# A change to a kernel

A Trainium2 kernel in Tile. Each change is traced through the code before it is run; then its result is given, and at the end why.

## The inputs

From the reference program:

~~~python
D_MODEL = 1024
BATCH = 1
SEQ = 2048
DEPTH = 1
CHUNK = 64
Q_BLOCK = 128
EPS = 1e-6
DA_HEADS = 4
DA_HEAD_DIM = 64
DA_V_DIM = 2 * DA_HEAD_DIM
DA_WIDTH = DA_HEADS * DA_V_DIM
ALIBI_MAX = 8.0
RET_HEADS = 4
RET_QK_DIM = 64
RET_V_DIM = 128
RET_WIDTH = RET_HEADS * RET_V_DIM
MIX_WIDTH = DA_WIDTH + RET_WIDTH
DA_Q_COLS = DA_HEADS * 2 * DA_HEAD_DIM
DA_K_COLS = DA_HEADS * 2 * DA_HEAD_DIM
DA_V_COLS = DA_WIDTH
RET_Q_COLS = RET_HEADS * RET_QK_DIM
RET_K_COLS = RET_HEADS * RET_QK_DIM
RET_V_COLS = RET_WIDTH
RET_G_COLS = RET_WIDTH
IN_COLS = DA_Q_COLS + DA_K_COLS + DA_V_COLS + RET_Q_COLS + RET_K_COLS + RET_V_COLS + RET_G_COLS
MOE_GROUPS = 4
MOE_EXPERTS_PER_GROUP = 8
MOE_EXPERTS = MOE_GROUPS * MOE_EXPERTS_PER_GROUP
MOE_TOP_K = 2
MOE_HIDDEN = 512
MOE_BLOCK = 128
kernel_name = "hybrid_diffattn_retention_hmoe"
_drawn_inputs = setup_inputs
def setup_inputs(seed: int = 0) -> dict:
    key = jax.random.key(seed)
    ks = jax.random.split(key, 20)
    f32 = jnp.float32
    L, D = DEPTH, D_MODEL
    def nrm(k, shape, scale):
        return jax.random.normal(k, shape, f32) * scale
    return {
        "x": nrm(ks[0], (BATCH, SEQ, D), 1.0),
        "attn_norm_g": 1.0 + nrm(ks[1], (L, D), 0.02),
        "w_in": nrm(ks[2], (L, D, IN_COLS), D ** -0.5),
        "da_lambda_q1": nrm(ks[3], (L, DA_HEAD_DIM), 0.1),
        "da_lambda_k1": nrm(ks[4], (L, DA_HEAD_DIM), 0.1),
        "da_lambda_q2": nrm(ks[5], (L, DA_HEAD_DIM), 0.1),
        "da_lambda_k2": nrm(ks[6], (L, DA_HEAD_DIM), 0.1),
        "da_subln_g": 1.0 + nrm(ks[7], (L, DA_V_DIM), 0.02),
        "w_out": nrm(ks[8], (L, MIX_WIDTH, D), MIX_WIDTH ** -0.5),
        "ffn_norm_g": 1.0 + nrm(ks[9], (L, D), 0.02),
        "router_group_w": nrm(ks[10], (L, D, MOE_GROUPS), D ** -0.5),
        "router_group_b": nrm(ks[11], (L, MOE_GROUPS), 0.01),
        "router_expert_w": nrm(ks[12], (L, D, MOE_EXPERTS), D ** -0.5),
        "router_expert_b": nrm(ks[13], (L, MOE_EXPERTS), 0.01),
        "expert_w_gate": nrm(ks[14], (L, MOE_EXPERTS, D, MOE_HIDDEN), D ** -0.5),
        "expert_w_up": nrm(ks[15], (L, MOE_EXPERTS, D, MOE_HIDDEN), D ** -0.5),
        "expert_w_down": nrm(ks[16], (L, MOE_EXPERTS, MOE_HIDDEN, D), MOE_HIDDEN ** -0.5),
        "final_norm_g": 1.0 + nrm(ks[17], (D,), 0.02),
    }
def setup_inputs(seed=0):
    import zlib
    import numpy as np
    out = dict(_drawn_inputs(seed))
    spreads = {}
    factors = {'da_lambda_q2': 141.296,
     'router_group_b': 19.145,
     'router_expert_b': 12.387,
     'final_norm_g': 23.808,
     'da_subln_g': 2.772,
     'ffn_norm_g': 3.469}
    for name, (base, spread) in spreads.items():
        noise = np.random.default_rng([zlib.crc32(name.encode()), seed]).standard_normal(out[name].shape)
        drawn = base * np.exp(spread * noise) if base else spread * noise
        out[name] = __import__('jax').numpy.asarray(drawn.astype(out[name].dtype))
    for name, factor in factors.items():
        out[name] = (out[name] * factor).astype(out[name].dtype)
    return out
~~~

## The kernel

This version passes the check below. Parts that the changes do not touch are left out, as marked.

~~~python
import functools
import math
from contextlib import ExitStack
import concourse.bass as bass
import concourse.tile as tile
from concourse import mybir
from concourse._compat import with_exitstack
from concourse.masks import make_identity
F32 = mybir.dt.float32
F32R = mybir.dt.float32r
BF = mybir.dt.bfloat16
I32 = mybir.dt.int32
U32 = mybir.dt.uint32
AF = mybir.ActivationFunctionType
OP = mybir.AluOpType
# ... lines 16 to 18 left out
D = 1024
NB = T // 128
KT = D // 128
# ... lines 22 to 25 left out
    for _ in range(3):
# ... lines 27 to 35 left out
    return bass.AP(tensor=ap.tensor, offset=ap.offset, ap=[[0, 128], [1, n]])
class K:
    pass
def split_psum(nc, hi, lo, ps, scale=None):
    if scale is None:
        nc.scalar.activation(hi, ps, AF.Copy)
        return nc.vector.tensor_sub(lo, ps, hi.bitcast(F32))
    else:
        nc.scalar.activation(hi, ps, AF.Copy, scale=scale)
        nc.vector.scalar_tensor_tensor(lo, ps, scale, hi.bitcast(F32), op0=OP.mult, op1=OP.subtract)
# ... lines 46 to 60 left out
class Proj:
# ... lines 62 to 71 left out
        self.slot = [None, pool("slot1", 1)]
        self.upper = ExitStack()
        self.slot[0] = self.upper.enter_context(k.tc.tile_pool(name="slot0", bufs=1, side="right", reuse_waits="tile"))
# ... lines 75 to 102 left out
        xt = self.stg.tile([128, D], F32, name="st", tag="st")
        self.k.nc.sync.dma_start(xt, self.k.x[b * 128:(b + 1) * 128, :])
        self.xs[b] = xt
    def load_w(self):
# ... lines 107 to 111 left out
        if c in (0, 1, 3):
            src = k.w_in[:, c * 512 + i * 128:c * 512 + (i + 1) * 128]
        else:
            src = k.w_in[i * 256:(i + 1) * 256, c * 512:(c + 1) * 512]
        src = src.rearrange("(t p) n -> p t n", p=128)
# ... lines 117 to 119 left out
    def split_w(self, u):
        nc = self.k.nc
        while self.nsplit < len(self.pieces):
# ... lines 123 to 126 left out
            hi = self.wsp.tile([128, 1024], F32R, name="whi")
            lo = self.wsp.tile([128, 1024], F32R, name="wlo")
# ... lines 129 to 134 left out
    def norm_x(self, b):
# ... lines 136 to 142 left out
        ss = sm.tile([128, 1], F32, name="ss")
# ... lines 144 to 151 left out
        for half in range(2):
            ps = self.pst.tile([128, 4, 128], F32, name="pt")
# ... lines 154 to 159 left out
    def colT(self, u, c, ct, g):
        k, nc = self.k, self.k.nc
        ps = self.psa.tile([128, 512], F32, name="pa")
# ... lines 163 to 167 left out
        if c == 3:
            st = self.stg.tile([128, 512], F32, name="st", tag="st")
# ... lines 170 to 172 left out
        st = self.stg.tile([128, 2, 512], F32R, name="st", tag="st")
# ... lines 174 to 180 left out
    def rows(self, u, c, b):
        k, nc = self.k, self.k.nc
        g, o = b // 4, (b % 4) * 128
        ps = self.psa.tile([128, 512], F32, name="pa")
        for t in range(KT):
            wh, wl = self.W[self.need[u][t // 2]]
            mm3(nc, ps, self.XH[g][:, t, o:o + 128], self.XL[g][:, t, o:o + 128], wh[:, t % 2], wl[:, t % 2], t == 0, t == KT - 1)
            yield 0.64
        bs = slice(b * 128, (b + 1) * 128)
        if c == 2:
            st = self.stg.tile([128, 2, 512], F32R, name="st", tag="st")
            split_psum(nc, st[:, 0], st[:, 1], ps)
            for i in range(2):
                nc.sync.dma_start(k.VS[i, bs, :], st[:, i, :].bitcast(F32))
        else:
            st = self.stg.tile([128, 512], F32, name="st", tag="st")
            nc.scalar.activation(st, ps, AF.Copy)
            nc.sync.dma_start((k.VR if c == 4 else k.GR)[bs, :], st)
# ... lines 199 to 250 left out
def att_head(k, s, h):
# ... lines 252 to 256 left out
    tab = k.dist
# ... lines 258 to 278 left out
    ss = k.bsm.tile([128, nq], F32, name="ss")
# ... lines 280 to 292 left out
        ps = []
# ... lines 294 to 319 left out
    def values(j):
# ... lines 321 to 323 left out
        def turn(t0):
            pt = k.pT.tile([128, 2, 256], F32, name="pT")
# ... lines 326 to 355 left out
        pt = k.pT.tile([128, 2, 256], F32, name="pT")
# ... lines 357 to 363 left out
    def finish(b0, b1):
# ... lines 365 to 374 left out
        rows = slice(g0 * 512 + b0 * 128, g0 * 512 + b1 * 128)
# ... lines 376 to 378 left out
        for _ in lv:
# ... lines 380 to 395 left out
def retention(k):
    nc, tc = k.nc, k.tc
    V, G = nc.vector, nc.gpsimd
# ... lines 399 to 408 left out
    def prepare(n):
        X = K()
        X.rows = ts = slice(n * 256, n * 256 + 256)
        X.kt = k.br.tile([128, 2, 256], F32, name="kt")
        for i in range(2):
            nc.sync.dma_start(X.kt[:, i], k.RT[2 + i][:, ts])
        X.q = [qz[pr, n % 2] for pr in range(2)]
# ... lines 416 to 418 left out
        X.vr = k.br.tile([128, 2, 512], F32, name="vr")
# ... lines 420 to 422 left out
        X.vd = k.br.tile([128, 2, 4, 128], F32, name="vd")
        G.tensor_mul(X.vd, X.vr.rearrange("p b (h e) -> p b h e", h=4),
                     k.vdec[:, None, :, None].to_broadcast([128, 2, 4, 128]))
        X.qd = []
# ... lines 427 to 431 left out
        X.th = k.br.tile([128, 2, 512], F32, name="th")
        nc.scalar.activation(X.th, gr, AF.Tanh, scale=0.5)
        V.scalar_tensor_tensor(X.th, X.th, 1.0, gr, op0=OP.add, op1=OP.mult)
        X.O = k.br.tile([128, 2, 4, 128], F32, name="O")
        X.ss = k.br.tile([128, 2, 4], F32, name="ss4")
# ... lines 437 to 450 left out
    st = [inner(nxt, 0, pr) for pr in range(2)]
    yield 1.2
    for b in range(NB):
        if b % 2 == 0:
            X = nxt
            nxt = prepare(b // 2 + 1) if b + 2 < NB else None
            vr, O, ss = X.vr, X.O, X.ss
        bb = b % 2
        st2 = []
        for pr in range(2):
# ... lines 461 to 473 left out
            for s in range(2):
                junk = k.br.tile([128, 128], F32, name="junk")
                nc.scalar.activation(junk, po[:, s * 128:(s + 1) * 128], AF.Square,
                                     accum_out=ss[:, bb, 2 * pr + s:2 * pr + s + 1])
# ... lines 478 to 482 left out
        st = st2
# ... lines 484 to 578 left out
        nc.scalar.activation(rd, rel, AF.Exp, scale=LGAM[hd])
# ... lines 580 to 584 left out
class OutProj:
    def __init__(self, k, ctx, outer):
# ... lines 587 to 589 left out
        self.bm = k.bm = outer.enter_context(k.tc.tile_pool(name="bm", bufs=7, side="right", reuse_waits="tile"))
# ... lines 591 to 595 left out
        k.ffg = k.rs.tile([128, D], F32, name="ffg")
# ... lines 597 to 613 left out
    def tile(self, name, shape, dt):
        if self.big:
            return self.bm.tile(shape, dt, name=name, tag=name, bufs={"ht": HB, "xT": XB}.get(name, 2))
        return self.bm.tile(shape, dt, name=name, tag="m4")
    def load(self, t):
# ... lines 619 to 621 left out
        hi = self.bw.tile([128, D], F32R, name="woh")
        lo = self.bw.tile([128, D], F32R, name="wol")
# ... lines 624 to 626 left out
    def mx(self, b):
        mx = self.tile("mx", [128, D], F32)
        self.k.nc.sync.dma_start(mx, self.k.MIX[b * 128:(b + 1) * 128, :])
        return mx
    def rows(self, b):
        ht = self.tile("ht", [128, D], F32)
        self.k.nc.sync.dma_start(ht, self.k.x[b * 128:(b + 1) * 128, :])
        return ht
    def mix(self, mx):
# ... lines 636 to 638 left out
        for q in range(2):
            pt = self.pT.tile([128, 512], F32, name="pF")
# ... lines 641 to 646 left out
    def half(self, half, m, ht):
# ... lines 648 to 654 left out
        nc.vector.tensor_add(ht[:, hs], ht[:, hs], ph)
    def blocks(self, at):
        n = 0
        for c in self.steps(at):
# ... lines 659 to 665 left out
    def steps(self, at):
# ... lines 667 to 670 left out
        prev = m = mx = ht = None
        for b in range(NB):
            while b >= k.ready or b == LAST - 1 and not k.att_done:
                yield 0
            if b == LAST:
                if prev:
                    todo = yield from self.router(*prev)
                    if todo:
                        self.logits(prev[0], prev[2], todo)
                    prev = None
                self.widen_all()
            if self.big and b >= min(at):
                self.sides.append(at.pop(min(at))())
            bs = slice(b * 128, (b + 1) * 128)
            if m is None:
                m = yield from self.mix(mx or self.mx(b))
            mx = self.mx(b + 1) if b + 1 < NB and b + 1 < k.ready else None
            if ht is None:
                ht = self.rows(b)
            hn = self.rows(b + 1) if HB == 3 and self.big and b + 1 < NB else None
            nxt = (yield from self.mix(mx)) if self.big and mx is not None else None
            yield from self.half(0, m, ht)
            todo = (yield from self.router(*prev)) if prev else None
            if b == NB - 1:
                self.sides.append(at[NB]())
            for i, w in enumerate(self.half(1, m, ht)):
                if i == LGA and todo:
                    self.logits(prev[0], prev[2], todo)
# ... lines 699 to 719 stand in the diff
        return r
    def scale(self, ht):
        k, nc = self.k, self.k.nc
        xn = self.tile("xn", [128, D], F32)
        ss = k.rs.tile([128, 1], F32, name="ssr", bufs=2)
        v = k.rs.tile([128, 1], F32, name="vr_", bufs=2)
        r = k.rs.tile([128, 1], F32, name="rr_", bufs=3)
        t_ = k.rs.tile([128, 1], F32, name="tr_", bufs=2)
        nc.scalar.activation(xn, ht, AF.Square, accum_out=ss)
        nc.vector.tensor_scalar(v, ss, 1.0 / D, EPS, op0=OP.mult, op1=OP.add)
        rsqrt_newton(nc, r, v, t_)
        self.xn = xn
# ... lines 732 to 742 stand in the diff
        parts = b < PARTS
        todo = []
        if not parts:
            xT = self.tile("xT", [128, KT, 128], F32)
        for q in range(2):
            pt = self.pT.tile([128, 512], F32, name="pF")
            for t in range(4):
                nc.tensor.transpose(pt[:, t * 128:(t + 1) * 128], ht[:, (4 * q + t) * 128:(4 * q + t + 1) * 128], k.ident)
            if parts:
                xs = self.tile("xT", [128, KT, 128], F32)
                xb = xs.rearrange("p a b -> p (a b)").bitcast(BF)
                x, x0, x1 = xs[:, 0:4].rearrange("p a b -> p (a b)"), xb[:, 1024:1536], xb[:, 1536:2048]
                x2 = k.rs.tile([128, 512], BF, name="xc", bufs=2)
                nc.scalar.activation(x0, pt, AF.Copy)
                nc.vector.tensor_sub(x, pt, x0)
                if X1:
                    nc.scalar.activation(x1, x, AF.Copy)
                else:
                    nc.gpsimd.tensor_copy(x1, x)
                nc.gpsimd.tensor_sub(x2, x, x1)
                todo.append((x0, x1, x2))
            else:
                nc.scalar.activation(xT[:, 4 * q:4 * q + 4].rearrange("p a b -> p (a b)"), pt, AF.Copy)
            yield 0.9
        if parts:
            return todo
        pl = (self.pA if PL else k.pF).tile([128, 512], F32, name="pF")
        for t in range(KT):
            nc.tensor.matmul(pl[:, :36], xT[:, t], k.wr[:, t], start=t == 0, stop=t == KT - 1)
        k.lg = nc.vector.scalar_tensor_tensor(k.LG[:, b], pl[:, :36], r, k.rb, op0=OP.mult, op1=OP.add)
    def logits(self, b, r, todo):
        k, nc = self.k, self.k.nc
        pl = k.pF.tile([128, 512], F32, name="pF")
        for q in range(2):
            for i in range(3):
                n = (3 - i) * 36
                for t in range(4):
                    nc.tensor.matmul(pl[:, :n], todo[q][i][:, t * 128:(t + 1) * 128], k.wr3[:, 4 * q + t, :n],
                                     start=q + i + t == 0, stop=q == 1 and i == 2 and t == 3)
        lg = k.rs.tile([128, 36], F32, name="lg", bufs=2)
        nc.scalar.activation(lg, pl[:, 72:108], AF.Copy)
        nc.vector.tensor_add(lg, lg, pl[:, 36:72])
        nc.vector.tensor_add(lg, lg, pl[:, 0:36])
        nc.vector.scalar_tensor_tensor(k.LG[:, b], lg, r, k.rb, op0=OP.mult, op1=OP.add)
def mixers(k, outer):
# ... lines 788 to 795 left out
    with ExitStack() as ctx:
        k.br = ctx.enter_context(tc.tile_pool(name="br", bufs=2, side="right", reuse_waits="tile"))
        k.pF = ctx.enter_context(tc.tile_pool(name="pF", bufs=3, side="right", reuse_waits="tile", space=PSUM))
        ret_consts(k)
        merge(tc, retention(k), 58, a, na * FR)
    with ExitStack() as ctx:
# ... lines 802 to 806 left out
        def early():
            yield from route(k, 0, 8)
            route_first(k)
            k.e0, k.e1 = (nc.sync.value_load(k.sid0[0:1, i:i + 1], min_val=0, max_val=31) for i in range(2))
# ... lines 811 to 813 left out
            for i, (j, part, q) in enumerate(pieces[:RAW + MORE]):
                k.ahead[j, part, q] = Moe.load(k, (k.e0, k.e1)[j], part, q, *((k.bm, "m4") if i >= RAW else ()))
                if i % EVERYL == EVERYL - 1:
                    yield
        at = {AT: early}
        done = 8
        for b, to in CUTS:
            at[b] = functools.partial(route, k, done, to - done)
            done = to
        merge(tc, op.blocks(at), OB, a, na * (1 - FA - FR))
        for _ in a:
            pass
        for g in op.sides:
            for _ in g:
                pass
        with tc.high_priority(HP):
            for _ in route(k, done, NB - done):
                pass
        k.rf = ctx.enter_context(tc.tile_pool(name="rf", bufs=1, reuse_waits="tile"))
        route_finish(k)
FA = 0.7
FR = 0.12
AT = 10
LAST = 12
SL = 4
EVERY = 1
CUTS = ((13, 12), (16, 14))
# ... lines 841 to 847 stand in the diff
XB = 1
PT = True
PARTS = 12
X1 = 1
LGA = 4
OB = 200
def route(k, b0, nb):
    nc = k.nc
    V = nc.vector
    bs = slice(b0, b0 + nb)
    def t(name, shape, dt=F32):
        return k.rs.tile([128] + shape, dt, name=name)
    gl = k.LG[:, bs, 0:4]
    m = t("m", [nb])
    V.tensor_reduce(m, gl, axis=AX.X, op=OP.max)
    ge = t("ge", [nb, 4])
    mb = m[:, :, None].to_broadcast([128, nb, 4])
# ... lines 865 to 867 left out
    V.tensor_reduce(gp, ge, axis=AX.X, op=OP.add)
    V.reciprocal(gp, gp)
    key = t("key", [nb, 4])
    V.tensor_tensor(key, gl, mb, op=OP.is_equal)
    V.tensor_mul(key, key, k.c4[:, None, :].to_broadcast([128, nb, 4]))
    V.tensor_reduce(m, key, axis=AX.X, op=OP.max)
    pen = t("pen", [nb, 4])
    V.tensor_tensor(pen, mb, k.c4[:, None, :].to_broadcast([128, nb, 4]), op=OP.is_equal)
    V.tensor_scalar(pen, pen, -NEG, NEG, op0=OP.mult, op1=OP.add)
    sel = t("sel", [nb, 32])
    V.tensor_tensor(sel.rearrange("p b (g e) -> p b g e", g=4), k.LG[:, bs, 4:36].rearrange("p b (g e) -> p b g e", g=4),
                    pen[:, :, :, None].to_broadcast([128, nb, 4, 8]), op=OP.add)
# ... lines 880 to 912 left out
    before = t("before", [nb, 32])
# ... lines 914 to 924 left out
    todo = []
# ... lines 926 to 950 left out
    V, G = nc.vector, nc.gpsimd
    def t(name, shape, dt=F32, p=128):
        x = rp.tile([p] + shape, dt, name=name)
        setattr(k, name, x)
        return x
# ... lines 956 to 968 left out
    V.tensor_scalar(k.quadi, k.quadi, 5, None, op0=OP.arith_shift_right)
    V.tensor_copy(t("quad", [1]), k.quadi)
# ... lines 971 to 984 left out
    V = nc.vector
# ... lines 986 to 998 left out
    V = nc.vector
# ... lines 1000 to 1012 left out
KEEP = ("sid", "rk", "P", "ia", "ib", "wa", "wb", "fia", "gia")
def route_first(k):
    nc = k.nc
    V = nc.vector
    key = k.rs.tile([128, 32], F32, name="key0")
    mx = k.rs.tile([128, 2], F32, name="mx0")
    ef = k.rs.tile([128, 2], F32, name="ef0")
    V.scalar_tensor_tensor(key, k.RUN, 64.0, k.i32, op0=OP.mult, op1=OP.subtract)
    for i in range(2):
        V.tensor_reduce(mx[:, i:i + 1], key, axis=AX.X, op=OP.min)
        V.tensor_scalar(k.oh0[:, i], key, mx[:, i:i + 1], None, op0=OP.is_equal)
        V.scalar_tensor_tensor(key, k.oh0[:, i], 1.0e6, key, op0=OP.mult, op1=OP.add)
    for i in range(2):
        V.scalar_tensor_tensor(key, k.oh0[:, i], 1.0, k.i32, op0=OP.mult, op1=OP.mult, accum_out=ef[:, i:i + 1])
    V.tensor_copy(k.sid0, ef)
def route_finish(k):
    nc = k.nc
    V = nc.vector
    def t(name, shape, dt=F32, p=128):
        x = (k.rp if name in KEEP else k.rf).tile([p] + shape, dt, name=name)
        setattr(k, name, x)
        return x
    def ps():
        return k.pF.tile([128, 512], F32, name="pF")
# ... lines 1037 to 1039 left out
    V.scalar_tensor_tensor(key, cnt, 64.0, e_row, op0=OP.mult, op1=OP.subtract)
    for i in range(2):
        V.scalar_tensor_tensor(key, k.oh0[:, i], (-2.0e6, -1.0e6)[i], key, op0=OP.mult, op1=OP.add)
    def sort():
        p1 = ps()
        nc.tensor.transpose(p1[:32, :128], key, k.ident)
# ... lines 1046 to 1049 left out
        rk = t("rk", [1], p=32)
        V.tensor_reduce(rk, g, axis=AX.X, op=OP.add)
        P = t("P", [32], p=32)
        V.tensor_scalar(P, e_row[:32], rk, None, op0=OP.is_equal)
        ec = t("ec", [128], p=32)
        V.tensor_copy(ec, k.prow[:32].to_broadcast([32, 128]))
        p2 = ps()
        nc.tensor.matmul(p2[:, :32], ec, P, start=True, stop=True)
        V.tensor_copy(t("sid", [32], I32), p2[:, :32])
# ... lines 1059 to 1084 stand in the diff
    for tab, p0, n, idx, w in lists:
        a = t("a" + idx, [2, 32], p=n)
        pp = t("pp" + idx, [1], p=n)
        V.tensor_scalar(pp, k.prow[:n], float(p0), None, op0=OP.add)
        V.tensor_scalar(a[:, 0], cnt[:n], pp, None, op0=OP.is_le)
        V.tensor_scalar(pp, pp, float(T), None, op0=OP.add)
        V.scalar_tensor_tensor(a[:, 0], a[:, 0], pp, tab[:, 0], op0=OP.mult, op1=OP.add)
        V.tensor_add(a[:, 0], a[:, 0], tab[:, 1])
        V.tensor_add(a[:, 1], tab[:, 2], tab[:, 3])
        V.tensor_add(a[:, 1], a[:, 1], tab[:, 4])
        if n < 128:
            continue
        x = t("x" + idx, [2], p=n)
        for i in range(2):
            V.scalar_tensor_tensor(t("y" + idx, [32], p=n), a[:, i], 1.0, k.oh0[:n, 0], op0=OP.mult, op1=OP.mult,
                                   accum_out=x[:, i:i + 1])
            V.tensor_copy(t(("f" if i == 0 else "g") + idx, [1], (I32, F32)[i], p=n), x[:, i:i + 1])
def units(k, p, ps):
    nc = k.nc
    V = nc.vector
    cnt = k.RUN
    e_row = k.i32
    def t(name, shape, dt=F32, p_=128):
        if shape == [128]:
            return p.tile([p_] + shape, dt, name="u_w", bufs=2)
        return p.tile([p_] + shape, dt, name="u_" + name, bufs=1)
    p5 = ps()
    nc.tensor.transpose(p5[:32, :128], cnt, k.ident)
    cap = t("cap", [1], p_=32)
    V.tensor_scalar(cap, k.rk, float(CAPS), 32.0, op0=OP.is_lt, op1=OP.mult)
    c64 = t("c64", [1], p_=32)
    V.tensor_scalar(c64, k.rk, float(CAP64), 32.0, op0=OP.is_lt, op1=OP.mult)
    V.scalar_tensor_tensor(cap, cap, 128.0, c64, op0=OP.add, op1=OP.add)
    V.tensor_scalar(c64, k.rk, float(job_order()[-1]), -128.0, op0=OP.is_equal, op1=OP.mult)
    u = t("u", [1], p_=32)
    V.tensor_scalar(u, p5[:32, 0:1], 128.0, None, op0=OP.is_gt)
    V.scalar_tensor_tensor(cap, c64, u, cap, op0=OP.mult, op1=OP.add)
    V.tensor_sub(u, p5[:32, 0:1], cap)
    V.tensor_scalar(u, u, 0.0, 127.0, op0=OP.max, op1=OP.add)
    ui = t("ui", [1], I32, p_=32)
    V.tensor_copy(ui, u)
    V.tensor_scalar(ui, ui, 7, None, op0=OP.arith_shift_right)
# ... lines 1127 to 1130 left out
    V.tensor_copy(wide, u.to_broadcast([32, 128]))
# ... lines 1132 to 1172 left out
def completion(k, p, ps):
    nc = k.nc
    V = nc.vector
    def t(name, shape, dt=F32, n=128, bufs=1):
        return p.tile([n] + shape, dt, name="c_" + name, bufs=bufs)
# ... lines 1178 to 1181 left out
    p0 = ps()
# ... lines 1183 to 1231 left out
    V.tensor_reduce(d, tmp, axis=AX.X, op=OP.add)
    yield
    di = t("di", [2, NB], I32)
    V.tensor_copy(di[:, 0], d)
    V.tensor_scalar(di[:, 1], di[:, 0], 7, None, op0=OP.arith_shift_right)
    hi = t("hi", [NB])
    V.tensor_copy(hi, di[:, 1])
    V.scalar_tensor_tensor(d, hi, -128.0, d, op0=OP.mult, op1=OP.add)
    oh = t("oh", [NB, 16], BF)
    V.tensor_tensor(oh, hi[:, :, None].to_broadcast([128, NB, 16]),
                    k.i32[:, None, :16].to_broadcast([128, NB, 16]), op=OP.is_equal)
    R = t("R", [NB, 35], BF)
    V.tensor_add(R[:, :, 32:35], wl[:, :, 0], wl[:, :, 1])
    for i in range(2):
        V.tensor_tensor(R[:, :, 16 * i:16 * i + 16], oh, k.R5[:, :, 0, i][:, :, None].to_broadcast([128, NB, 16]), op=OP.mult)
    p3 = ps()
    for b0 in range(0, NB, 8):
# ... lines 1249 to 1252 left out
        for b in range(8):
            nc.tensor.matmul(p3[:, :35], sl[:, b], R[:, b0 + b],
                             start=b0 + b == 0, stop=b0 + b == NB - 1)
    pf = t("pf", [16])
    V.tensor_copy(pf, p3[:, 0:16])
    V.tensor_add(pf, pf, p3[:, 16:32])
    V.tensor_copy(k.perm, pf)
    V.tensor_reduce(k.wl, p3[:, 32:35], axis=AX.X, op=OP.add)
# ... lines 1261 to 1263 left out
    V.tensor_tensor(bad, s1, k.thr, op=OP.is_lt)
    b1 = t("b1", [1])
    V.tensor_reduce(b1, bad, axis=AX.X, op=OP.add)
# ... lines 1267 to 1269 left out
    V.tensor_scalar(b1, b1, 1.0, None, op0=OP.min)
    k.redo = t("redo", [1], I32)
    V.tensor_copy(k.redo, b1)
def job_order():
    heavy = [[0, 4, 5, 1, 6, 7, 8, 2, 9, 10, 11, 3, 12, 13, 14, 15], list(range(16)), [4, 5, 0, 6, 7, 1, 8, 9, 10, 2, 11, 12, 3, 13, 14, 15]][ORD]
    light = list(range(CAPS, 30))
    order = [31, 30]
    for c in MIXED:
        order.append((heavy if c == "h" else light).pop(0))
    return order
# ... lines 1280 to 1288 stand in the diff
DG = 2
SIDE = 1
SQ = (0, 1, 3)
SP = 100
ORD = 1
class Moe:
    def __init__(self, k, ctx):
        self.k = k
        def pool(name, bufs, **kw):
            return ctx.enter_context(k.tc.tile_pool(name=name, bufs=bufs, reuse_waits="tile", **kw))
        self.wp = pool("mw", WP, side="right")
        self.xp = pool("mx", 2)
        self.acc = pool("macc", 6, space=PSUM)
        self.pt = pool("mpt", 2, space=PSUM)
    def tile(self, name, shape, dt=F32, bufs=None):
        return self.xp.tile(shape, dt, name=name, tag=name, **({"bufs": bufs} if bufs else {}))
    def fetch(self, e, part, q):
        k, nc = self.k, self.k.nc
        early = e is k.e0 and part < 2
        r = k.ahead.pop((0 if e is k.e0 else 1 if e is k.e1 else 2, part, q), None)
        if r is None:
            r = self.load(k, e, part, q)
        hi = self.wp.tile([128, 1024], F32R, name="mh")
        lo = self.wp.tile([128, 1024], F32R, name="ml")
# ... lines 1313 to 1326 stand in the diff
        return hi, lo
    @staticmethod
    def load(k, e, part, q, pool=None, tag="mr"):
        nc = k.nc
        r = (pool or k.raw).tile([128, 1024], F32, name="mr", tag=tag)
        w = (k.expert_w_gate, k.expert_w_up, k.expert_w_down)[part]
        if part < 2:
            src = w[bass.ds(e, 1)].rearrange("a (p t) n -> p (a t) n", t=KT)[:, 2 * q:2 * q + 2]
            dst = r.rearrange("p (t n) -> p t n", t=2)
        else:
            src = w[bass.ds(e, 1), q * 128:(q + 1) * 128, :].rearrange("a p n -> p (a n)")
            dst = r
        nc.sync.dma_start(dst, src)
        return r
    def gather(self, X):
        k, nc = self.k, self.k.nc
        for n, idx, ix in ((128, X.idx, X.ix), (X.no, X.idxo, X.ixo)):
            if idx is None:
# ... lines 1345 to 1354 stand in the diff
                    nc.gpsimd.indirect_dma_start(out=xg[:, g * 256:(g + 1) * 256], out_offset=None, in_=v,
                                                 in_offset=bass.IndirectOffsetOnAxis(ap=ix[:, g], axis=0))
            X.xg.append(xg)
    def rows(self, X):
        k, nc = self.k, self.k.nc
        hi = self.tile("xhi", [128, KT, 128], F32R)
        lo = self.tile("xlo", [128, KT, 128], F32R)
        X.x = (hi, lo)
        if X.ix is not None:
            self.turned(hi, lo, X.xg[0], 4)
        else:
            xc = X.xg[0].rearrange("p (d t) -> p t d", t=KT)
            for q in range(2):
                pt = self.pt.tile([128, 512], F32, name="pt")
                for t in range(4):
                    nc.tensor.transpose(pt[:, t * 128:(t + 1) * 128], xc[:, 4 * q + t], k.ident)
                st = split_psum(nc, hi[:, 4 * q:4 * q + 4].rearrange("p a b -> p (a b)"),
                                lo[:, 4 * q:4 * q + 4].rearrange("p a b -> p (a b)"), pt)
            if X.e is k.e0:
                k.split0 = st
        if X.idxo is not None:
            m = X.no
            X.xo = self.tile("xov", [128, KT, 2 * m], F32R, bufs=1)
            if X.ixo is not None:
                self.turned(X.xo[:, :, 0:m], X.xo[:, :, m:2 * m], X.xg[1], m // 32)
                return
            xc = X.xg[1].rearrange("p (d t) -> p t d", t=KT)
            pt = self.pt.tile([128, 512], F32, name="pt")
            for t in range(KT):
                nc.tensor.transpose(pt[:, t * m:(t + 1) * m], xc[:m, t], k.ident[:m, :m])
            split_psum(nc, X.xo[:, :, 0:m], X.xo[:, :, m:2 * m], pt[:, :KT * m].rearrange("p (a b) -> p a b", a=KT))
    def turned(self, hi, lo, xg, n):
        nc = self.k.nc
        x = self.tile("xT", [128, KT, 128], bufs=1)[:, :, :n * 32]
        nc.vector.transpose(x.rearrange("p t (g b) -> p g t b", b=32),
                            xg[:, :n * 256].rearrange("p (g a t) -> p g t a", g=n, t=KT))
        nc.scalar.activation(hi, x, AF.Copy)
        nc.vector.tensor_sub(lo, x, hi.bitcast(F32))
    def gate_up(self, X, between):
        k, nc = self.k, self.k.nc
        over = X.idxo is not None
        ps = [self.acc.tile([128, 512], F32, name="acc") for _ in range(2 + 2 * over)]
        for q in range(4):
            for part in range(2):
                hi, lo = self.fetch(X.e, part, q)
                for t in range(2):
# ... lines 1401 to 1403 left out
                    mm3(nc, ps[part], X.x[0][:, c], X.x[1][:, c], hi[:, s], lo[:, s], a, z)
                    if over:
                        mm2(nc, ps[2 + part], X.xo[:, c], hi[:, s], lo[:, s], a, z)
            between(q)
        sg = self.tile("sg", [128, 512])
        self.silu = nc.scalar.activation(sg, ps[0], AF.Silu)
        nc.vector.scalar_tensor_tensor(sg, sg, X.w, ps[1], op0=OP.mult, op1=OP.mult)
        X.h = sg
        if over:
            m = X.no
            s0 = self.tile("s0", [m, 2, 512], bufs=1)
            for i in range(2):
                nc.scalar.activation(s0[:, i], ps[2 + i][m:2 * m], AF.Copy)
                nc.vector.tensor_add(s0[:, i], s0[:, i], ps[2 + i][0:m])
            nc.scalar.activation(s0[:, 0], s0[:, 0], AF.Silu)
            nc.vector.scalar_tensor_tensor(s0[:, 0], s0[:, 0], X.wo, s0[:, 1], op0=OP.mult, op1=OP.mult)
            X.ho = s0[:, 0]
    def hidden(self, X):
        k, nc = self.k, self.k.nc
        X.hh = self.tile("hhi", [128, 512], F32R, bufs=1)
        X.hl = self.tile("hlo", [128, 512], F32R, bufs=1)
# ... lines 1425 to 1431 stand in the diff
            pt = self.pt.tile([128, 512], F32, name="pt")
            for t in range(4):
                nc.tensor.transpose(pt[:, t * m:(t + 1) * m], X.ho[:, t * 128:(t + 1) * 128], k.ident[:m, :m])
            split_psum(nc, X.hv[:, :, 0:m], X.hv[:, :, m:2 * m], pt[:, :4 * m].rearrange("p (a b) -> p a b", a=4))
    def down_last(self, X, f, C, B):
        k, nc = self.k, self.k.nc
        ps = [self.acc.tile([128, 512], F32, name="acc") for _ in range(2)]
        w = [self.fetch(X.e, 2, t) for t in range(4)]
        ss = f.p.tile([128, 3], F32, name="fs3", bufs=1)
        s2 = f.p.tile([128, 2], F32, name="fs2", bufs=1)
        g = self.tile("xg", [128, D])
        o = f.junk()
        at = None
        for half in range(2):
            s = slice(half * 512, (half + 1) * 512)
            for t in range(4):
# ... lines 1448 to 1465 stand in the diff
        over = X.idxo is not None
        ps = [self.acc.tile([128, 512], F32, name="acc") for _ in range(2 + 2 * over)]
        for t in range(4):
            hi, lo = self.fetch(X.e, 2, t)
            c = slice(t * 128, (t + 1) * 128)
            for half in range(2):
                s = slice(half * 512, (half + 1) * 512)
                mm3(nc, ps[half], X.hh[:, c], X.hl[:, c], hi[:, s], lo[:, s], t == 0, t == 3)
                if over:
                    mm2(nc, ps[2 + half], X.hv[:, t], hi[:, s], lo[:, s], t == 0, t == 3)
        y = self.k.bm.tile([128, D], F32, name="y", tag="m4")
        for half in range(2):
            nc.scalar.activation(y[:, half * 512:(half + 1) * 512], ps[half], AF.Copy)
        st = self.put(y, X.idx, apart)
        if over:
            y = self.k.bm.tile([128, D], F32, name="y", tag="m4")
            m = X.no
            for half in range(2):
                s = slice(half * 512, (half + 1) * 512)
                nc.scalar.activation(y[:m, s], ps[2 + half][m:2 * m], AF.Copy)
                nc.vector.tensor_add(y[:m, s], y[:m, s], ps[2 + half][0:m])
            self.put(y[:m], X.idxo, apart + [st])
    def put(self, y, idx, apart=()):
        k, nc = self.k, self.k.nc
        st = nc.gpsimd.indirect_dma_start(out=k.H[:, :], out_offset=bass.IndirectOffsetOnAxis(ap=idx, axis=0),
                                          in_=y, in_offset=None, compute_op=OP.add)
        for x in apart:
            k.tc.declare_no_dep(st.ins, x.ins, reason="other rows")
        return st
class Job(K):
    def __init__(self, e, idx, w, idxo=None, wo=None):
        self.e, self.idx, self.w, self.idxo, self.wo, self.xg = e, idx, w, idxo, wo, []
        self.ix = self.ixo = None
        self.no = idxo.shape[0] if idxo is not None else 0
def experts(k):
    nc, tc = k.nc, k.tc
    with ExitStack() as ctx:
# ... lines 1503 to 1505 left out
        jobs = []
        for r in order:
            e = nc.sync.value_load(k.sid[0:1, r:r + 1], min_val=0, max_val=31) if r < 30 else (k.e1, k.e0)[r - 30]
            c = slice(r, r + 1)
            X = Job(e, k.ia[:, c], k.wa[:, c], *((k.ib[:more(r), c], k.wb[:more(r), c]) if r < CAPS else ()))
            if r not in (order[0], order[-1]):
                X.ix, X.ixo = k.iaq[:, :, c], k.ibq[:, :more(r) // 32, c] if r < CAPS else None
            jobs.append(X)
        X = jobs[0]
        X.idx, X.w = k.fia, k.gia
# ... lines 1516 to 1523 stand in the diff
            yield from completion(k, f.p, pt)
        side = sides()
        C = [None] * NB
        def loads(n):
            for c in range(NB):
                if DONE[c] == n:
                    C[c] = f.load(k.perm[:, c:c + 1])
        def column(n, step):
            for c in range(NB):
                if DONE[c] == n:
                    if step == 0:
                        with tc.issue_after(m.hi_at.ins):
                            f.square(C[c])
                    elif step == 1:
                        with tc.issue_after(m.lo_at.ins):
                            f.scale(C[c])
                    else:
                        f.store(C[c])
        for n, X in enumerate(jobs):
            def between(q):
                if n >= SIDE and q in SQ:
                    with tc.high_priority(SP):
                        next(side, None)
                if q < 3:
                    if q and n < 31:
                        column(n - 3, q - 1)
                    elif n == 31:
                        if q == 1:
                            loads(29)
                        column(28, q)
                if n == 31 and q == 1:
                    m.down(jobs[30], f.loads)
                    C[15] = f.load(k.perm[:, 15:16])
                    C[14] = f.load(k.perm[:, 14:15])
                elif n and q == (1 if n < 31 else 0):
                    m.hidden(jobs[n - 1])
                if n == 0 and q == 0:
                    m.gather(jobs[1])
# ... lines 1562 to 1568 stand in the diff
                    column(n - 3, 2)
# ... lines 1570 to 1578 stand in the diff
        m.down_last(X, f, C[15], C[14])
        f.store(C[15])
        f.store(C[14])
        n = nc.values_load(k.redo[0:1, 0:1], min_val=0, max_val=1)
        with tc.For_i(0, n, 1):
            nc.gpsimd.indirect_dma_start(out=k.H[:, :], out_offset=bass.IndirectOffsetOnAxis(ap=jobs[-1].idx, axis=0),
                                         in_=C[15].sum, in_offset=None)
            n = nc.values_load(k.nu[0:1, 0:1], min_val=0, max_val=64)
            with tc.For_i(0, n, 1) as u:
                e = nc.sync.value_load(k.uei[0:1, bass.ds(u, 1)], min_val=0, max_val=31)
                uc = m.tile("uc", [128, 3], bufs=1)
                nc.vector.tensor_copy(uc, k.ucol[:, :, bass.ds(u, 1)].rearrange("p a b -> p (a b)"))
                pa = m.pt.tile([128, 512], F32, name="pt")
# ... lines 1592 to 1610 left out
                ix = m.tile("ix", [128, 1], I32, bufs=1)
                nc.vector.tensor_copy(ix, tb[:, 7:8])
                X = Job(e, ix, tb[:, 2:3])
                m.gather(X)
                m.rows(X)
                m.gate_up(X, lambda q: None)
                m.hidden(X)
                m.down(X, [])
            with tc.For_i(0, NB, 1) as c:
                ix = f.p.tile([128, 1], I32, name="ix", bufs=1)
                nc.vector.tensor_copy(ix, k.perm[:, bass.ds(c, 1)])
                F = f.load(ix)
# ... lines 1623 to 1628 stand in the diff
        self.k = k
        self.loads, self.stores = [], []
        self.p = ctx.enter_context(k.tc.tile_pool(name="fin", bufs=2, reuse_waits="tile"))
        self.fg = self.p.tile([128, D], F32, name="fg", bufs=1)
        k.nc.scalar.dma_start(self.fg, bcast_rows(k.final_norm_g, D))
    def load(self, idx):
        k = self.k
        C = K()
        C.idx = idx
        C.h = k.bm.tile([128, D], F32, name="fh", tag="m4")
        self.loads.append(k.nc.gpsimd.indirect_dma_start(out=C.h, out_offset=None, in_=k.H[:, :],
                                                         in_offset=bass.IndirectOffsetOnAxis(ap=idx, axis=0)))
        return C
    def junk(self):
        return self.p.tile([128, D], BF, name="fo", bufs=1)
    def square(self, C):
        C.ss = self.p.tile([128, 1], F32, name="fs", bufs=3)
        C.sq = self.k.nc.scalar.activation(self.junk(), C.h, AF.Square, accum_out=C.ss)
    def root(self, ss, n):
# ... lines 1648 to 1650 left out
        nc.vector.tensor_scalar(v, ss, 1.0 / D, EPS, op0=OP.mult, op1=OP.add)
        rsqrt_newton(nc, r, v, t_)
        return r
    def scale(self, C):
        C.done = self.k.nc.vector.scalar_tensor_tensor(C.h, C.h, self.root(C.ss, 1), self.fg, op0=OP.mult, op1=OP.mult)
    def store(self, C, again=False):
        k = self.k
        st = k.nc.gpsimd.indirect_dma_start(out=k.out[:, :], out_offset=bass.IndirectOffsetOnAxis(ap=C.idx, axis=0),
                                            in_=C.h, in_offset=None)
        if not again:
            for x in self.stores:
                k.tc.declare_no_dep(st.ins, x.ins, reason="other rows")
            self.stores.append(st)
@with_exitstack
def tile_kernel(ctx, tc, a, out, stop=None):
# ... lines 1666 to 1670 left out
    for n, ap in a.items():
        if n == "x":
            continue
        setattr(k, n, ap[0] if len(ap.shape) > 1 else ap)
    dram = ctx.enter_context(tc.tile_pool(name="dram", bufs=1, reuse_waits="tile", space=bass.MemoryType.DRAM))
# ... lines 1676 to 1685 left out
    k.XN2 = scr("XN2", [T + 192, D])
    consts = ctx.enter_context(tc.tile_pool(name="consts", bufs=1, reuse_waits="tile"))
    k.ident = consts.tile([128, 128], F32, name="ident")
# ... lines 1689 to 1715 left out
~~~

## The check

Each version is built for the chip and then run in the instruction-level simulator with its race detector on. The run must end, and the outputs must be finite and agree with the reference within bounds. A version can fail by a data race, a semaphore race, a deadlock, NaN or inf, wrong values, a read of memory that it has not written, or a refusal by the build. The simulator fills memory that was never written with NaN and refuses most reads of bytes that still belong to an earlier tile. Tile gives a tile its slot at its first write; tiles of one tag take their slots in the order in which the code first writes them, while other ready work may be reordered; a deadlock over slots is found when the kernel is built.

## Change 1, to the kernel above

~~~diff
--- before.py
+++ after.py
@@ -699,21 +699,17 @@
                     todo = None
                 yield w
             nc.sync.dma_start(k.H[bs, :], ht)
-            if b < NB - 1 or not LATE:
+            if b < NB - 1:
                 prev = (b, ht, self.norm(b, ht))
             m, ht = nxt, (ht if b == NB - 1 else hn)
         with k.tc.high_priority(HP):
-            if LATE:
-                r = self.scale(ht)
-                prev = (NB - 1, ht, r)
-            todo = yield from self.router(*prev)
-            if todo:
-                self.logits(prev[0], prev[2], todo)
-        if LATE == 1:
-            with k.tc.issue_after(k.lg.ins):
-                self.normed(NB - 1, ht, r)
-        elif LATE:
-            self.normed(NB - 1, ht, r)
+            hg = self.tile("mx", [128, D], F32)
+            nc.vector.tensor_mul(hg, ht, k.ffg)
+            r = self.scale(ht)
+            nc.scalar.activation(self.xn, hg, AF.Copy, scale=r)
+            nc.sync.dma_start(k.XN2[(NB - 1) * 128:NB * 128, :], self.xn)
+            for _ in self.router(NB - 1, ht, r):
+                pass
     def norm(self, b, ht):
         r = self.scale(ht)
         self.normed(b, ht, r)
@@ -732,11 +728,7 @@
         return r
     def normed(self, b, ht, r):
         k, nc, xn = self.k, self.k.nc, self.xn
-        if b == NB - 1 and LATE == 2:
-            nc.scalar.activation(xn, ht, AF.Copy, scale=r)
-            nc.gpsimd.tensor_mul(xn, xn, k.ffg)
-        else:
-            nc.vector.scalar_tensor_tensor(xn, ht, r, k.ffg, op0=OP.mult, op1=OP.mult)
+        nc.vector.scalar_tensor_tensor(xn, ht, r, k.ffg, op0=OP.mult, op1=OP.mult)
         nc.sync.dma_start(k.XN2[b * 128:(b + 1) * 128, :], xn)
     def router(self, b, ht, r):
         k, nc = self.k, self.k.nc
@@ -841,7 +833,6 @@
 WOP = 1
 PRI = 100
 HP = 100
-LATE = 2
 PL = True
 HB = 3
 EVERYL = 99
@@ -1059,26 +1050,35 @@
     lists = ((k.TA, 0, 128, "ia", "wa"), (k.TB, 128, 64, "ib", "wb"))
     entries(k, lists, t)
     sort()
+    p3 = ps()
+    at = t("at", [384], p=32)
+    o = 0
     for tab, p0, n, idx, w in lists:
-        a = getattr(k, "a" + idx)
-        for i, (name, dt) in enumerate(((idx, I32), (w, F32))):
-            p3 = ps()
-            nc.tensor.transpose(p3[:32, :n], a[:, i], k.ident[:n, :n])
-            at = t(f"at{idx}{i}", [n], p=32)
-            V.tensor_copy(at, p3[:32, :n])
-            p4 = ps()
-            nc.tensor.matmul(p4[:n, :32], at, k.P, start=True, stop=True)
-            k.listed = V.tensor_copy(t(name, [32], dt, p=n), p4[:n, :32])
-            if i == 0:
-                p5 = ps()
-                a4 = k.LG[:32].rearrange("p b n -> p (b n)")[:, :4 * n].rearrange("p (g i b) -> p g i b", i=4, b=32)
-                nc.scalar.activation(a4, at.rearrange("p (g b) -> p g b", b=32)[:, :, None, :].to_broadcast([32, n // 32, 4, 32]), AF.Copy)
-                for g in range(n // 32):
-                    nc.tensor.matmul(p5[:, 32 * g:32 * g + 32], a4[:, g].rearrange("p i b -> p (i b)"), k.P, start=True, stop=True)
-                q = (k.TA if idx == "ia" else k.TBw).bitcast(I32)[:, 0:n // 32]
-                setattr(k, idx + "q", q)
-                V.tensor_scalar(q, p5[:, :n].rearrange("p (g e) -> p g e", e=32), 4.0, k.quad,
-                                op0=OP.mult, op1=OP.add)
+        for i in range(2):
+            nc.tensor.transpose(p3[:32, o:o + n], getattr(k, "a" + idx)[:, i], k.ident[:n, :n])
+            o += n
+    k.turned = V.tensor_copy(at, p3[:32, :384])
+    a4 = (k.LG[:32].rearrange("p b n -> p (b n)")[:, :512], t("a4", [256], p=32))
+    for x, o, g in ((a4[0], 0, 4), (a4[1], 256, 2)):
+        src = at[:, o:o + 32 * g].rearrange("p (g b) -> p g b", b=32)
+        nc.scalar.activation(x.rearrange("p (g i b) -> p g i b", i=4, b=32), src[:, :, None, :].to_broadcast([32, g, 4, 32]), AF.Copy)
+    p4 = ps()
+    o = 0
+    for i, (tab, p0, n, idx, w) in enumerate(lists):
+        for c in range(2):
+            x = 64 * i + 32 * c
+            nc.tensor.matmul(p4[:n, x:x + 32], at[:, o:o + n], k.P, start=True, stop=True)
+            o += n
+    for g in range(6):
+        nc.tensor.matmul(p4[:, 128 + 32 * g:160 + 32 * g], a4[g // 4][:, g % 4 * 128:g % 4 * 128 + 128], k.P, start=True, stop=True)
+    for i, (tab, p0, n, idx, w) in enumerate(lists):
+        q = (k.TA if idx == "ia" else k.TBw).bitcast(I32)[:, 0:n // 32]
+        setattr(k, idx + "q", q)
+        V.tensor_scalar(q, p4[:, 128 + 128 * i:128 + 128 * i + n].rearrange("p (g e) -> p g e", e=32), 4.0, k.quad,
+                        op0=OP.mult, op1=OP.add)
+    for i, (tab, p0, n, idx, w) in enumerate(lists):
+        V.tensor_copy(t(idx, [32], I32, p=n), p4[:n, 64 * i:64 * i + 32])
+        V.tensor_copy(t(w, [32], F32, p=n), p4[:n, 64 * i + 32:64 * i + 64])
 def entries(k, lists, t):
     V = k.nc.vector
     cnt = k.RUN
@@ -1280,9 +1280,7 @@
 MIXED = "lh" * 12 + "hhhhll"
 RAW = 9
 WP = 8
-EP = 6
 EL = 3
-EG = 3
 MORE = 7
 R0 = 0.1
 W0 = 0.6
@@ -1313,14 +1311,8 @@
         if early:
             with k.tc.issue_after(k.last.ins):
                 nc.scalar.activation(hi, r, AF.Copy)
-            if 2 * q + part < EG:
-                nc.gpsimd.tensor_sub(lo, r, hi.bitcast(F32))
-            elif 2 * q + part < EP:
-                with k.tc.issue_after(k.gathered.ins):
-                    nc.gpsimd.tensor_sub(lo, r, hi.bitcast(F32))
-            else:
-                with k.tc.issue_after((k.listed if 2 * q + part < EP + EL else k.split0).ins):
-                    nc.vector.tensor_sub(lo, r, hi.bitcast(F32))
+            with k.tc.issue_after((k.turned if 2 * q + part < EL else k.split0).ins):
+                nc.vector.tensor_sub(lo, r, hi.bitcast(F32))
         else:
             self.hi_at = nc.scalar.activation(hi, r, AF.Copy)
             self.lo_at = nc.vector.tensor_sub(lo, r, hi.bitcast(F32))
@@ -1345,10 +1337,8 @@
                 continue
             xg = self.tile("xg", [128, D])
             if ix is None:
-                st = nc.gpsimd.indirect_dma_start(out=xg[:n], out_offset=None, in_=k.XN2[:, :],
-                                                  in_offset=bass.IndirectOffsetOnAxis(ap=idx, axis=0))
-                if X.e is k.e0:
-                    k.gathered = st
+                nc.gpsimd.indirect_dma_start(out=xg[:n], out_offset=None, in_=k.XN2[:, :],
+                                             in_offset=bass.IndirectOffsetOnAxis(ap=idx, axis=0))
             else:
                 v = k.XN2.rearrange("t (i d) -> (t i) d", i=4)
                 for g in range(n // 32):
@@ -1425,7 +1415,8 @@
         pt = self.pt.tile([128, 512], F32, name="pt")
         for t in range(4):
             nc.tensor.transpose(pt[:, t * 128:(t + 1) * 128], X.h[:, t * 128:(t + 1) * 128], k.ident)
-        self.hl_at = split_psum(nc, X.hh, X.hl, pt)
+        self.hh_at = nc.scalar.activation(X.hh, pt, AF.Copy)
+        self.hl_at = nc.vector.tensor_sub(X.hl, pt, X.hh.bitcast(F32))
         if X.idxo is not None:
             m = X.no
             X.hv = self.tile("hv", [128, 4, 2 * m], F32R, bufs=1)
@@ -1448,18 +1439,15 @@
                 c = slice(t * 128, (t + 1) * 128)
                 mm3(nc, ps[half], X.hh[:, c], X.hl[:, c], w[t][0][:, s], w[t][1][:, s], t == 0, t == 3)
             nc.vector.tensor_add(C.h[:, s], C.h[:, s], ps[half])
-            at = nc.scalar.activation(o[:, s], C.h[:, s], AF.Square, accum_out=ss[:, half:half + 1])
-            if half == 0:
-                with k.tc.issue_after(at.ins):
-                    nc.scalar.activation(f.junk(), B.h, AF.Square, accum_out=s2[:, 1:2])
-            gm = nc.vector.tensor_mul(g[:, s], C.h[:, s], f.fg[:, s])
-            if half == 0:
-                with k.tc.issue_after(gm.ins):
-                    nc.vector.tensor_mul(B.h, B.h, f.fg)
+            with k.tc.issue_after((at or self.hh_at).ins):
+                at = nc.scalar.activation(o[:, s], C.h[:, s], AF.Square, accum_out=ss[:, half:half + 1])
+                if half == 0:
+                    at = nc.scalar.activation(f.junk(), B.h, AF.Square, accum_out=s2[:, 1:2])
+            nc.vector.tensor_mul(g[:, s], C.h[:, s], f.fg[:, s])
         nc.vector.tensor_add(s2[:, 0:1], ss[:, 0:1], ss[:, 1:2])
         r = f.root(s2, 2)
-        nc.scalar.activation(B.h, B.h, AF.Copy, scale=r[:, 1:2])
-        nc.vector.tensor_scalar(g, g, r[:, 0:1], None, op0=OP.mult)
+        nc.scalar.activation(g, g, AF.Copy, scale=r[:, 0:1])
+        nc.vector.scalar_tensor_tensor(B.h, B.h, r[:, 1:2], f.fg, op0=OP.mult, op1=OP.mult)
         C.sum, C.h = C.h, g
     def down(self, X, apart):
         k, nc = self.k, self.k.nc
@@ -1516,8 +1504,9 @@
         k.perm = f.p.tile([128, NB], I32, name="perm", bufs=1)
         k.wl = f.p.tile([128, 1], F32, name="wl", bufs=1)
         jobs[-1].idx, jobs[-1].w = k.perm[:, NB - 1:], k.wl
-        m.gather(jobs[0])
-        m.rows(jobs[0])
+        with tc.high_priority(FIRST):
+            m.gather(jobs[0])
+            m.rows(jobs[0])
         pt = lambda: m.pt.tile([128, 512], F32, name="pt")
         def sides():
             yield from units(k, f.p, pt)
@@ -1562,7 +1551,11 @@
                 if q == 2 and n + 1 < 32:
                     if n < 31:
                         loads(n - 2)
-                    m.rows(jobs[n + 1])
+                    if n:
+                        m.rows(jobs[n + 1])
+                    else:
+                        with tc.issue_after(k.split0.ins):
+                            m.rows(jobs[1])
                     if n + 2 < 32:
                         m.gather(jobs[n + 2])
                 if q == 3 and n < 31:
@@ -1570,9 +1563,9 @@
             m.gate_up(X, between)
             if 0 < n < 31:
                 m.down(jobs[n - 1], f.loads)
-        with tc.issue_after(m.silu.ins):
+        m.hidden(X)
+        with tc.issue_after(m.hh_at.ins):
             f.square(C[13])
-        m.hidden(X)
         with tc.issue_after(m.hl_at.ins):
             f.scale(C[13])
         f.store(C[13])
@@ -1623,6 +1616,7 @@
                 f.square(F)
                 f.scale(F)
                 f.store(F, True)
+FIRST = 400
 DONE = (11, 13, 15, 17, 19, 20, 21, 23, 24, 25, 26, 27, 28, 29, 30, 30)
 class Final:
     def __init__(self, k, ctx):
~~~

### Trace

1. Hunks in order.
 - `steps` tail: LATE goes. A new `hg` (tag "mx") takes `ht*k.ffg`, ScalarE writes `self.xn`, a DMA writes XN2 rows of block 15, and `router` runs to its end.
 - `normed`: the LATE branch goes.
 - `route_finish`: one PSUM tile p3 (384 columns), one p4 (320 columns), SBUF `at` [32,384], `a4` [32,256], `k.turned` in place of `k.listed`.
 - Constants EP, EG and LATE go; FIRST=400 comes.
 - `fetch`: early `lo` moves wholly to VectorE, after `k.turned` or `k.split0`.
 - `gather`: `k.gathered` goes.
 - `hidden`: split_psum is written out and gives `hh_at`.
 - `down_last`: the ScalarE squares are chained by `issue_after`; the final scalings swap engines.
 - `experts`: priority on jobs[0], an edge on rows(jobs[1]), and `hidden(X)` moves before `square(C[13])`.

2. Tail of `steps`. At b=15 `mx` is None because `b + 1 < NB` is false, so does `hg` find a slot? The tag "mx" has 2 buffers while `big` is set, and earlier mx tiles end with their `mix`. `self.xn` comes from `scale` before it is read. `scale` writes xn as the Square output, and the later Copy overwrites it on the same tile with tracked order. `router(15,...)` has `parts = b < PARTS` false (15 < 12), so it ends in the write of `k.LG[:, b]`, and nothing is returned that would need `logits`. The product order (h·g)·r differs from (h·r)·g by rounding only. Closed by those lines.

3. `route_finish`, transposes. Widths are 128, 128, 64, 64, so o runs 0, 128, 256, 320 and ends at 384. The input `a[:, i]` is [n,32] and the output [32,n]. 384 fp32 is 1536 bytes, inside one 2 KiB bank. `k.turned` copies [32,384] into `at`, which has the same shape.

4. `a4`. The first is LG[:32] flattened, 16·36=576 columns, cut to 512; g=4 gives 4·4·32=512. The second is 256 columns with g=2, which is 256. `at[:, 256:320]` is the index row of list ib, as the transposes placed it. LG was already overwritten here before the change.

5. p4. The matmuls with x=0, 32, 64, 96 write [n,32]. The six others write columns 128+32g to 320. All have `start=True, stop=True`. Could one start spoil a neighbour? The Trainium skill's PSUM page says a first matmul clears bits over the bank, not data, and none of these groups accumulates. `a4[g // 4][:, g % 4 * 128:...]` reads columns 0..512, then 0..256 for g=4,5. The reads `128+128*i` with n columns match: ia at 128..256, ib at 256..320. The copies of ia, wa, ib, wb read columns 0, 32, 64 and 96 on n partitions, all written. Growth in rf is 1 KiB; the pool total cannot be formed from the printed lines.

6. `fetch`. Eight early pieces (q 0..3, part 0..1): values 0..2 wait on `k.turned`, 3..7 on `k.split0`. Who sets `split0`? `rows(jobs[0])`: order[0]=31, so e is `(k.e1,k.e0)[1]`, ix is None, and `split_psum` returns its VectorE subtraction. It is traced before `gate_up`. Do the early pieces hold a slot that gather or rows of jobs[0] needs? The latter take "xg", "xhi", "xlo" and PSUM "pt"; the pieces hold "mr", "mh", "ml". There are 8 buffers for 8 pieces, so no cycle appears.

7. `experts` start. The priority block keeps its tiles first in code order for "xg" and "pt". The edge on rows(jobs[1]) touches VectorE instructions and points backwards to split0. No trouble there.

8. `hidden` writes the same two operations. `hh_at` exists before both uses, since `m.hidden(X)` now precedes `square(C[13])` and `down_last`.

9. `down_last`, ScalarE order against slots. `o = f.junk()` and `junk` is `self.p.tile([128, D], BF, name="fo", bufs=1)`: one slot for every fo tile. Trip half=0: the Square writes `o[:, 0:512]`, so `o` takes the slot. Then `at = nc.scalar.activation(f.junk(), B.h, ...)` writes a second fo tile, which needs the slot that `o` holds. Trip half=1: the Square writes `o[:, 512:1024]`, so `o` is not released until that instruction is done, as a tile's release depends on all its accessors.

10. Was that sound before? The half=1 Square had no edge on B's Square; only B's Square followed the half=0 one. B's Square could therefore go last, after both writes of `o`, and the single slot sufficed.

11. What does the change add? In trip half=1, `issue_after((at or self.hh_at).ins)` has `at` equal to B's Square, so the half=1 Square (also ScalarE) must issue behind B's Square. B's Square waits for the slot; the slot waits for the half=1 Square; that one waits for B's Square. Could the second fo tile take the slot before `o`? Tiles of a tag are first written in code order, and the half=0 Square comes first in code. Even the other order would not rescue the chain, since both are of tag "fo". The cycle stands on every schedule.

12. Rest of `down_last`: `nc.scalar.activation(g, g, AF.Copy, scale=r[:, 0:1])` and the scalar_tensor_tensor on B.h with `f.fg` have legal SBUF operands, and B.h is no longer multiplied by fg twice.

13. Weighing: the arithmetic of the new routing table holds. The cycle over the one "fo" slot in `down_last` is certain and is met while the kernel is scheduled, before any simulation. The forecast is a deadlock found at build.

Verdict before the run: it deadlocks (chance of passing: 4 in 100).

### Result

The version deadlocked.

~~~text
DeadlockException: Deadlock detected!
Tile fo_21438 (needed by I-21439, InstActivation from kernel.py::1445) is waiting for a slot of tag 'fo' (without tag= or offset=, a tile's tag is its name) of pool 'fin' (bufs=1); all of that tag's slots are held by fo_21423.
If the tiles on a line above must be live at the same time, raise bufs= for their tag or give some of them another tag.
  line 1706, in kernel: with tile.TileContext(nc, schedule_with_timeline_sim=True) as tc:
~~~

## Trying a fix

Steps 9 to 11 found it: `fo_21438` is the tile of B's Square (`I-21439`, line 1445), and `fo_21423` is `o`, holding the one slot of `fin`. A repair must free `o`'s slot before B's Square; one junk tile per Square keeps the new order.

~~~diff
--- before.py
+++ after.py
@@ -1432,5 +1432,4 @@
         s2 = f.p.tile([128, 2], F32, name="fs2", bufs=1)
         g = self.tile("xg", [128, D])
-        o = f.junk()
         at = None
         for half in range(2):
@@ -1441,5 +1440,5 @@
             nc.vector.tensor_add(C.h[:, s], C.h[:, s], ps[half])
             with k.tc.issue_after((at or self.hh_at).ins):
-                at = nc.scalar.activation(o[:, s], C.h[:, s], AF.Square, accum_out=ss[:, half:half + 1])
+                at = nc.scalar.activation(f.junk()[:, s], C.h[:, s], AF.Square, accum_out=ss[:, half:half + 1])
                 if half == 0:
                     at = nc.scalar.activation(f.junk(), B.h, AF.Square, accum_out=s2[:, 1:2])
~~~

Each of the three junk tiles now has a single ScalarE write, so each frees the slot before the next Square, and the code order of first writes agrees with the edges. The patch adds no bytes and the written values are never read. The remaining risk is the larger `rf` pool, the early pieces waiting on `k.split0`, and the widened priority block. These look sound on printed lines, so passing is likely. Chance of passing: 85 in 100.

The patched version passed the check.

The run confirms that one short-lived junk tile per Square ends the build's deadlock and that the outputs agree in the simulator; the patched version was not run on a chip. The patch cures the fault for the check and gives up no part of the change. "A repair must free `o`'s slot" is too strong: `bufs=2` would serve, given room. "The one slot of `fin`" is the one of tag "fo". The priority block is new, not widened, and the printed lines could not show that the larger `rf` pool fits, since its total rests on left-out lines; the build settled that.

## Why change 1 failed

The deciding rule is Tile's: a slot stays held until all accessors of its tile are done, and tiles of one tag are first written in code order. Before the change, of these three Squares only B's was held, behind half 0's. Half 1's Square had no edge to it and could go first, so `o` could give up the slot.

On a chip. The build stops while the instructions are being ordered, so no program exists and nothing reaches a chip.

The trace in hindsight. Steps 9 to 11 decided it. Two sentences are false, and neither moved the verdict. Step 11 says that the other order of the two tiles would not rescue the chain. It would: B's Square is traced under the edge to `self.hh_at` and not behind half 0's Square, so with the slot first it could finish and free the slot for `o`. Only the rule that tiles of one tag are first written in code order rules that out. Step 12 says that B.h is no longer multiplied by fg twice, but before the change it was multiplied once, by `nc.vector.tensor_mul(B.h, B.h, f.fg)`. Recounted: 128+128+64+64 is 384 columns, 1536 bytes; p4 ends at column 320; the early pieces number 8. The patched version shows that the rest of the changed code, including the routing table of steps 3 to 5 and the issue edges of steps 6 and 7, builds and agrees with the reference in the simulator. Step 5 left the pool total open, and step 6's claim of no cycle rested partly on left-out lines.

To carry over. When an edge such as that of `issue_after` makes one instruction wait for another, check whether the other must first get a slot of a tag whose slots are all held by tiles that cannot be released before the waiting instruction has run. With `bufs=1` a single such tile is enough.
